# A change to a kernel

A Trainium2 kernel in raw Bass for eight cores. Each change is traced through the code before it is run; then its result is given, and at the end why.

## The inputs

From the reference program:

~~~python
D_MODEL = 1024
BATCH = 8
SEQ = 2048
DEPTH = 1
DEC_BATCH = 128
DEC_SEQ = 4
HG_HEADS = 4
HG_DK = 128
HG_DV = 128
HG_WIDTH = HG_HEADS * HG_DK
GDN_HEADS = 4
GDN_DK = 128
GDN_DV = 128
GDN_QK = GDN_HEADS * GDN_DK
GDN_V = GDN_HEADS * GDN_DV
CONV_W = 4
CONV_CH = 2 * GDN_QK + GDN_V
MEM_LEN = 256
MEM_HEADS = 4
MEM_HD = 128
MEM_WIDTH = MEM_HEADS * MEM_HD
N_BRANCH = 3
FF_RAW = -(-8 * D_MODEL // 3)
FFN_HIDDEN = -(-FF_RAW // 256) * 256
IN_WIDTH = 4 * HG_WIDTH + CONV_CH + GDN_V + 2 * GDN_HEADS + MEM_WIDTH + N_BRANCH * D_MODEL
CHUNK = 64
EPS = 1e-6
F32 = jnp.float32
def setup_inputs(seed: int = 0) -> dict:
    key = jax.random.key(seed)
    ks = iter(jax.random.split(key, 32))
    def nrm(shape, scale):
        return jax.random.normal(next(ks), shape, F32) * scale
    def gain(shape):
        return 1.0 + nrm(shape, 0.05)
    a_log = jnp.log(jax.random.uniform(next(ks), (DEPTH, GDN_HEADS), F32, 1.0, 16.0))
    dtv = jnp.exp(jax.random.uniform(next(ks), (DEPTH, GDN_HEADS), F32,
                                     math.log(1e-3), math.log(1e-1)))
    dt_bias = dtv + jnp.log(-jnp.expm1(-dtv))
    return {
        "x_prompt": nrm((BATCH, SEQ, D_MODEL), 1.0),
        "x_sample": nrm((DEC_BATCH, DEC_SEQ, D_MODEL), 1.0),
        "mem_prompt": nrm((BATCH, MEM_LEN, D_MODEL), 1.0),
        "cache_mem_k": nrm((DEPTH, DEC_BATCH, MEM_LEN, MEM_HEADS, MEM_HD), 1.0),
        "cache_mem_v": nrm((DEPTH, DEC_BATCH, MEM_LEN, MEM_HEADS, MEM_HD), 1.0),
        "state_hgrn": nrm((DEPTH, DEC_BATCH, HG_HEADS, HG_DK, HG_DV), 0.5),
        "state_gdn": nrm((DEPTH, DEC_BATCH, GDN_HEADS, GDN_DK, GDN_DV), 0.1),
        "state_gdn_conv": nrm((DEPTH, DEC_BATCH, CONV_W - 1, CONV_CH), 1.0),
        "hg_lb_logits": nrm((DEPTH + 1, HG_WIDTH), 0.5),
        "g_pre_mix": gain((DEPTH, D_MODEL)),
        "w_in": nrm((DEPTH, D_MODEL, IN_WIDTH), D_MODEL ** -0.5),
        "w_conv": nrm((DEPTH, CONV_W, CONV_CH), 0.5),
        "a_log": a_log,
        "dt_bias": dt_bias,
        "g_hg_out": gain((DEPTH, HG_WIDTH)),
        "g_gdn_out": gain((DEPTH, GDN_DV)),
        "g_mem": gain((DEPTH, D_MODEL)),
        "w_mem_kv": nrm((DEPTH, D_MODEL, 2 * MEM_WIDTH), D_MODEL ** -0.5),
        "w_br_hg": nrm((DEPTH, HG_WIDTH, D_MODEL), HG_WIDTH ** -0.5),
        "w_br_gdn": nrm((DEPTH, GDN_V, D_MODEL), GDN_V ** -0.5),
        "w_br_mem": nrm((DEPTH, MEM_WIDTH, D_MODEL), MEM_WIDTH ** -0.5),
        "w_out": nrm((DEPTH, D_MODEL, D_MODEL), D_MODEL ** -0.5),
        "g_post_mix": gain((DEPTH, D_MODEL)),
        "g_pre_ffn": gain((DEPTH, D_MODEL)),
        "w_ffn_in": nrm((DEPTH, D_MODEL, 2 * FFN_HIDDEN), D_MODEL ** -0.5),
        "w_ffn_out": nrm((DEPTH, FFN_HIDDEN, D_MODEL), FFN_HIDDEN ** -0.5),
        "g_post_ffn": gain((DEPTH, D_MODEL)),
    }
~~~

## The kernel

This version passes the check below. Parts that the changes do not touch are left out, as marked.

~~~python
import numpy as np
import ml_dtypes
import concourse.bass as bass
import concourse.mybir as mybir
from concourse.ap import AP
from concourse.bass_utils import run_bass_kernel_spmd
F32 = mybir.dt.float32
BF16 = mybir.dt.bfloat16
AF = mybir.ActivationFunctionType
ALU = mybir.AluOpType
NCORES = 8
D = 1024
# ... lines 13 to 16 left out
MEM = 256
FFH = 2816
INW = 7688
EPS = 1e-6
LN_HALF = float(np.log(0.5))
# ... lines 22 to 24 left out
def make_consts():
    c = {}
    s = np.arange(128)[:, None]
    t = np.arange(128)[None, :]
    s6 = np.arange(64)[:, None]
    t6 = np.arange(64)[None, :]
    same = s6 // 4 == t6 // 4
    def half(a):
        z = np.zeros((128, a.shape[1]), np.float32)
        z[:64] = a
        return z
    c["ident"] = np.eye(128)
# ... lines 37 to 50 stand in the diff
    c["scan_s"] = np.broadcast_to(np.arange(256)[None, :] % 4 != 0, (128, 256))
    c["cmneg"] = np.broadcast_to(-1.0 * (t6 // 4 == np.arange(16)[:, None]).reshape(1, 1024), (128, 1024))
    c["bm"] = s // 4 == np.arange(16)[None, :]
    u = np.arange(128)[None, :]
    t = np.arange(128)[:, None]
    for k in range(7):
        m = ((t >> (k + 1)) == (u >> (k + 1))) & ((t >> k) != (u >> k)) & (t > u)
        c["lm%d" % k] = m + np.eye(128)
    c["lm7"] = c["lm0"].T
# ... lines 60 to 64 left out
    arr = np.concatenate([np.asarray(a, np.float32) for a in c.values()], axis=1)
# ... lines 66 to 85 left out
def bc_mid(t_ap, n):
    return AP(t_ap.tensor, t_ap.offset, [list(t_ap.ap[0]), [0, n], list(t_ap.ap[1])])
# ... lines 88 to 103 left out
    def up(self, signal):
        stage = signal.split("_")[0] + "_" + self.name
        self.total[stage] = self.total.get(stage, 0) + 1
        if self.dry:
            sem, at = self.counts.setdefault(signal, (stage, []))
            assert sem == stage, signal
            at.append(self.total[stage])
        return self.sems[stage]
    def wait_ge(self, signal, val):
        if self.dry or val <= 0:
            return
        sem = signal
        if signal in self.counts:
            sem, at = self.counts[signal]
            val = at[val - 1]
        else:
            assert signal in self.sems or "ld" in signal or "st" in signal, signal
        if val > self.seen.get(sem, 0):
            self.h.wait_ge(self.sems[sem], val)
            self.seen[sem] = val
# ... lines 124 to 144 left out
def emit_program(counts, dry):
    nc = bass.Bass("TRN2", target_bir_lowering=False)
    S = Sems(nc)
# ... lines 148 to 184 left out
    PS = [nc.alloc_psum_tensor("psb%d" % i, [128, 512], F32) for i in range(8)]
    PSB = [p.bitcast(BF16) for p in PS]
# ... lines 187 to 189 left out
    sb = Mem(nc, SB_BASE)
# ... lines 191 to 195 left out
    def C(name, n=128, m=None):
        o, w = CONST_OFFS[name]
        return cst[0:n, o:o + (w if m is None else m)]
    ident = C("ident")
# ... lines 200 to 207 left out
    def setup_dve(e):
        h = e.h
        e.wait_ge("ld_vec", 16)
        h.tensor_tensor(out=vc("tmp4", 0, 4), in0=vc("l1", 0, 4), in1=vc("l0", 0, 4),
                        op=ALU.subtract).then_inc(e.up("su_l"), 1)
# ... lines 213 to 215 left out
        h.tensor_scalar(out=vc("tmp4", 0, 4), in0=vc("tmp4", 0, 4), scalar1=1.0, scalar2=None,
                        op0=ALU.add).then_inc(e.up("su_l"), 1)
# ... lines 218 to 220 left out
        h.tensor_scalar(out=vc("oml", 0, 4), in0=vc("lb", 0, 4), scalar1=-1.0, scalar2=1.0,
                        op0=ALU.mult, op1=ALU.add).then_inc(e.up("su_l"), 1)
# ... lines 223 to 231 left out
    def setup_act(e):
        e.wait_ge("su_l", 1)
        e.h.activation(out=vc("tmp4", 0, 4), in_=vc("tmp4", 0, 4), func=AF.Exp).then_inc(e.up("su_exp"), 1)
        e.wait_ge("ld_rows", 16)
        e.h.activation(out=rows[:, 8:16], in_=rows[:, 8:16], func=AF.Exp).then_inc(e.up("su_rows"), 1)
# ... lines 237 to 245 left out
    def norm_act(e, pre, bufs, tiles):
# ... lines 247 to 249 left out
        for r in range(n + 1):
            if r >= 1:
# ... lines 252 to 254 left out
                e.h.activation(out=stat[0:rows, 32 + t:33 + t], in_=stat[0:rows, t:t + 1], func=AF.Ln,
                               scale=1.0 / D, bias=EPS).then_inc(e.up(pre + "ln"), 1)
                e.wait_ge(pre + "ln", t + 1)
                e.h.activation(out=stat[0:rows, 64 + t:65 + t], in_=stat[0:rows, 32 + t:33 + t], func=AF.Exp,
                               scale=-0.5).then_inc(e.up(pre + "ex"), 1)
                e.wait_ge(pre + "ex", t + 1)
                e.wait_ge(pre + "tr", t - 2)
                e.h.activation(out=xs[t % 3][0:rows, :], in_=xb[t % 3][0:rows, :], func=AF.Copy,
                               scale=stat[0:rows, 64 + t:65 + t]).then_inc(e.up(pre + "xs"), 1)
# ... lines 264 to 268 left out
    def norm_pe(e, pre, bufs, tiles):
        e.wait_ge("ld_cst", 16)
        for t, (_, rows, _) in enumerate(tiles):
            e.wait_ge(pre + "xs", t + 1)
            e.wait_ge(pre + "out", t - 2)
            for k in range(8):
                ins = e.h.transpose(out=PSB[t % 3][:, k * 128:k * 128 + rows],
                                    in_=bufs[1][t % 3][0:rows, k * 128:(k + 1) * 128],
                                    identity=C("ident", rows, rows))
# ... lines 278 to 287 left out
    sb = Mem(nc, OFF_W)
# ... lines 289 to 297 left out
    glnv = sb("glnv", [128, 4, 128], F32)
# ... lines 299 to 303 left out
    qT = sb("qT", [128, 4, 128], BF16)
    knT = sb("knT", [128, 4, 128], BF16)
    vT = sb("vT", [128, 4, 128], BF16)
    sqk = sb("sqk", [128, 4, 128], BF16)
# ... lines 308 to 327 stand in the diff
    vbt_2 = [sb("vbt%d" % i, [128, 4, 128], BF16) for i in two]
    Tn = [sb("Tn%d" % i, [128, 4, 128], BF16) for i in two]
    PTb = [sb("PT%d" % i, [128, 4, 128], BF16) for i in two]
    Vb = sb("Vb", [128, 4, 128], BF16)
# ... lines 332 to 338 left out
    ogs_2 = [sb("ogs%d" % i, [128, 512], BF16) for i in two]
    hv_2 = [sb("hv%d" % i, [128, 512], BF16) for i in two]
# ... lines 341 to 343 left out
    eG_2 = [sb("heG%d" % i, [128, 4, 128], F32) for i in two]
    qt_2 = [sb("hqt%d" % i, [128, 4, 128], BF16) for i in two]
    kt_2 = [sb("hkt%d" % i, [128, 4, 128], BF16) for i in two]
    thg_2 = [sb("hthg%d" % i, [128, 512], F32) for i in two]
# ... lines 348 to 370 left out
    def h4(t, W, n=128):
        return t[0:n, :].rearrange("p (h t) -> p h t", h=4)[:, :, 0:W]
    def width(n):
        return 64 if n == 16 else 128
    def mk(name, n, m=None):
        return C(name + ("_s" if n == 16 else "_p"), width(n), m)
    HLAG = 1
    def of(pair, n):
        return pair[2 if n == 16 else n % 2]
    USES = []
    BANK = {}
    FREED = {
        "crt0": lambda n: ("a_crh", 1), "crt1": lambda n: ("a_crh", 2),
# ... lines 384 to 392 stand in the diff
    }
    def use(e, name, n):
        i = len(USES)
        if i >= 3:
            prev, m = USES[i - 3]
            e.wait_ge(*FREED[prev](m))
        USES.append((name, n))
        BANK[name, n] = i % 3
        return PS[i % 3]
    def bank(name, n):
        return PS[BANK[name, n]]
# ... lines 404 to 406 left out
        src, W = x_rows(n)
# ... lines 408 to 410 left out
        W = width(n)
# ... lines 412 to 416 left out
    def x_rs_act(e, n):
        W = width(n)
# ... lines 419 to 422 left out
        e.h.activation(out=xst[0:W, 34 + n:35 + n], in_=xst[0:W, 17 + n:18 + n], func=AF.Exp,
                       scale=-0.5).then_inc(e.up("x_rs"), 1)
    def x_xs_pool(e, n):
        W = width(n)
# ... lines 427 to 429 left out
    def x_tr_pe(e, n):
        W = width(n)
        use(e, "x", n)
        e.wait_ge("x_xs", n + 1)
        for k in range(8):
            ins = e.h.transpose(out=PSB[BANK["x", n]][:, k * 128:k * 128 + W], in_=xs[n % 2][0:W, k * 128:(k + 1) * 128],
                                identity=C("ident", W, W))
        ins.then_inc(e.up("x_tr"), 1)
    def x_out_dve(e, n):
        W = width(n)
# ... lines 440 to 446 left out
        W = width(n)
# ... lines 448 to 486 left out
        h.tensor_tensor(out=dgw[:, :, :], in0=AP(cst, CONST_OFFS["ident"][0], [[NCONST, 128], [0, 48], [1, 128]]),
                        in1=AP(vec, VC["w_conv"], [[NVEC, 128], [1, 48], [0, 128]]), op=ALU.mult)
# ... lines 489 to 496 left out
        W = width(n)
# ... lines 498 to 502 left out
    def g_exp_act(e, n):
        W = width(n)
        e.wait_ge("a_n8", n + 1)
        e.h.activation(out=l8[0:W, :], in_=n8[0:W, :], func=AF.Exp, scale=-1.0).then_inc(e.up("a_e8"), 1)
        e.wait_ge("a_e8", n + 1)
        e.h.activation(out=l8[0:W, :], in_=l8[0:W, :], func=AF.Ln, bias=1.0).then_inc(e.up("a_l8"), 1)
    def g_x8_dve(e, n):
        h = e.h
        W = width(n)
        e.wait_ge("a_pab", n + 1)
        b = bank("ab", n)
        e.wait_ge("a_gs", n)
        h.tensor_tensor(out=x8[0:W, 0:4], in0=b[0:W, 0:4], in1=rows[0:W, 0:4], op=ALU.add)
        h.tensor_scalar(out=x8[0:W, 4:8], in0=b[0:W, 4:8], scalar1=-1.0, scalar2=None, op0=ALU.mult).then_inc(e.up("a_xb"), 1)
        e.wait_ge("a_xb", n + 1)
        h.scalar_tensor_tensor(out=n8[0:W, :], in0=x8[0:W, :], scalar=-1.0, in1=x8[0:W, :], op0=ALU.mult,
                               op1=ALU.max).then_inc(e.up("a_n8"), 1)
    def g_gs_pool(e, n):
        h = e.h
        W = width(n)
        e.wait_ge("a_l8", n + 1)
        h.tensor_scalar(out=n8[0:W, :], in0=x8[0:W, :], scalar1=0.0, scalar2=None, op0=ALU.max).then_inc(e.up("a_g0"), 1)
        e.wait_ge("a_g0", n + 1)
        h.tensor_tensor(out=n8[0:W, :], in0=n8[0:W, :], in1=l8[0:W, :], op=ALU.add).then_inc(e.up("a_g1"), 1)
        e.wait_ge("a_g1", n + 1)
# ... lines 528 to 534 stand in the diff
        e.wait_ge("a_g4", n + 1)
        h.tensor_copy(out=gs[0:W, 1, :], in_=n8[0:W, :]).then_inc(e.up("a_g5"), 1)
        e.wait_ge("a_g5", n + 1)
        h.tensor_tensor(out=n8[0:W, :], in0=n8[0:W, :], in1=gs[0:W, 1, :], op=ALU.subtract).then_inc(e.up("a_g6"), 1)
        e.wait_ge("a_g6", n + 1)
        h.tensor_copy(out=gs[0:W, 2, :], in_=n8[0:W, :]).then_inc(e.up("a_gs"), 1)
    def project(e, n, g):
        h = e.h
        W = width(n)
        if n == 16 and g == 0:
            e.wait_ge("ld_crow", 16)
            for half in range(2):
                use(e, "crt%d" % half, n)
                pb = PSB[BANK["crt%d" % half, n]]
                for cc in range(6):
                    c = 6 * half + cc
                    ins = h.transpose(out=pb[:, cc * 48:(cc + 1) * 48], in_=crow[0:48, c * 128:(c + 1) * 128],
                                      identity=C("ident", 48, 48))
# ... lines 553 to 555 left out
        b = use(e, "c%d" % g, n)
# ... lines 557 to 562 left out
    def place_act(e, n, g):
# ... lines 564 to 571 left out
        if n == 16:
            h.activation(out=cx[:, 4 * g:4 * g + 4, :, 3:7],
                         in_=h4(b, 64).rearrange("p c (i t) -> p c i t", i=NS), func=AF.Copy).then_inc(e.up("a_cx"), 1)
        else:
            if n == 15:
                h.activation(out=ccv[:, 4 * g:4 * g + 4, :], in_=h4(b, 128)[:, :, 125:128],
                             func=AF.Copy).then_inc(e.up("a_ccv"), 1)
            h.activation(out=cext[:, 4 * g:4 * g + 4, 3:131], in_=h4(b, 128), func=AF.Copy).then_inc(e.up("a_cx"), 1)
    def history_dve(e):
        e.wait_ge("a_conv", 48)
        e.wait_ge("a_chd", 16)
        for half in range(2):
            e.wait_ge("a_crt", half + 1)
            src = PSB[BANK["crt%d" % half, 16]][:, 0:288].rearrange("p (c i j) -> p c i j", c=6, i=NS)
            e.h.tensor_copy(out=cx[:, 6 * half:6 * half + 6, :, 0:3], in_=src).then_inc(e.up("a_crh"), 1)
    def a_pe(e, n):
        h = e.h
        W = width(n)
        smp = n == 16
        xc = xc_3[n % 3]
        def proj4(name, col0):
            b = use(e, name, n)
            for cc in range(4):
                for k in range(8):
                    ins = h.matmul(b[:, cc * 128:cc * 128 + W], lhsT=wgd[:, k, col0 + cc * 128:col0 + (cc + 1) * 128],
                                   rhs=xc[:, k, 0:W], start=(k == 0), stop=(k == 7))
# ... lines 598 to 614 stand in the diff
            for cc in range(4):
                c = 4 * g + cc
                for j in range(4):
                    rhs = cx[:, c, :, j:j + 4] if smp else cext[:, c, j:j + W]
                    ins = h.matmul(b[:, cc * 128:cc * 128 + W], lhsT=dgw[:, j * 12 + c, :], rhs=rhs,
                                   start=(j == 0), stop=(j == 3))
            ins.then_inc(e.up("a_conv"), 1)
        if smp:
            for cb in range(3):
                b = use(e, "cv%d" % cb, n)
# ... lines 625 to 629 left out
        yield
        b = use(e, "gt", n)
        e.wait_ge("a_gs", n + 1)
        for part in range(3):
            h.matmul(b[0:W, 0:4], lhsT=mk("tri", n), rhs=gs[0:W, part, 0:4], start=(part == 0), stop=False)
# ... lines 635 to 641 stand in the diff
        b = use(e, "eb", n)
        for hd in range(4):
            for part in range(3):
                ins = h.matmul(b[:, hd * 128:hd * 128 + W], lhsT=row(part, hd, 128), rhs=mk("tri", n),
# ... lines 646 to 652 stand in the diff
        yield
        conv(2)
        yield
        yield
# ... lines 657 to 663 stand in the diff
        for hd in range(4):
            ins = h.transpose(out=PSB[BANK["vt", n]][0:W, hd * 128:(hd + 1) * 128], in_=vT[:, hd, 0:W], identity=ident)
        ins.then_inc(e.up("a_vt"), 1)
        if n < 16:
            g_ab_pe(e, n + 1)
        proj4("z", 1536).then_inc(e.up("a_pz"), 1)
        yield
        b = use(e, "ss", n)
        e.wait_ge("a_sqk", n + 1)
        for hd in range(4):
# ... lines 674 to 677 left out
        b = use(e, "kk", n)
        e.wait_ge("a_kn", n + 1)
        for hd in range(4):
# ... lines 681 to 687 left out
        for hd in range(4):
# ... lines 689 to 691 left out
        for hd in range(4):
# ... lines 693 to 698 left out
    def a_act(e, n):
        h = e.h
        W = width(n)
        smp = n == 16
        def silu(g):
            e.wait_ge("a_conv", 3 * n + g + 1)
            h.activation(out=th[:, 4 * g:4 * g + 4, 0:W], in_=h4(bank("v%d" % g, n), W), func=AF.Tanh,
                         scale=0.5).then_inc(e.up("a_th"), 1)
        if smp:
            for cb in range(3):
                e.wait_ge("a_pcv", cb + 1)
                h.activation(out=cvo[:, cb * 512:(cb + 1) * 512], in_=bank("cv%d" % cb, n)[0:64, :],
                             func=AF.Copy).then_inc(e.up("a_cvo"), 1)
        place_act(e, n, 2)
        yield
# ... lines 714 to 720 stand in the diff
        e.wait_ge("a_eb", n + 1)
# ... lines 722 to 730 stand in the diff
        if n + 2 <= 16:
            x_sq_act(e, n + 2)
        yield
        silu(2)
# ... lines 735 to 749 stand in the diff
        yield
        if n < 16:
            g_exp_act(e, n + 1)
        if n + 2 <= 16:
            x_rs_act(e, n + 2)
# ... lines 755 to 763 left out
    def a_pool(e, n):
        h = e.h
        W = width(n)
# ... lines 767 to 774 left out
        h.tensor_tensor(out=of(sqq_2, n)[:, 0:4 * W].rearrange("p (h t) -> p h t", h=4), in0=qT[:, :, 0:W],
# ... lines 776 to 779 left out
            g_gs_pool(e, n + 1)
        yield
        yield
        yield
    def a_dve(e, n):
# ... lines 785 to 791 stand in the diff
            if g == 0:
                e.wait_ge("a_sqq", n)
            h.scalar_tensor_tensor(out=dst[g][:, :, 0:W], in0=th[:, 4 * g:4 * g + 4, 0:W], scalar=1.0,
                                   in1=h4(bank("v%d" % g, n), W), op0=ALU.add, op1=ALU.mult).then_inc(e.up("a_cst"), 1)
        yield
# ... lines 797 to 807 stand in the diff
        yield
        silu(2)
        if n < 15:
            e.wait_ge("a_conv", 3 * n + 3)
            h.tensor_copy(out=cext[:, :, 0:3], in_=cext[:, :, 128:131]).then_inc(e.up("a_chd"), 1)
# ... lines 813 to 820 left out
        h.tensor_tensor(out=of(vbt_2, n)[0:W, :, :], in0=PSB[BANK["vt", n]][0:W, 0:512].rearrange("p (h d) -> p h d", h=4),
# ... lines 822 to 825 left out
        h.scalar_tensor_tensor(out=zsg[:, :, 0:W], in0=zsg[:, :, 0:W], scalar=1.0, in1=h4(bank("z", n), W),
                               op0=ALU.add, op1=ALU.mult).then_inc(e.up("a_zst"), 1)
        yield
        e.wait_ge("a_ln", n + 1)
        h.tensor_tensor(out=knT[:, :, 0:W], in0=cact[:, :, 0:W], in1=glnv[:, :, 0:W], op=ALU.mult).then_inc(e.up("a_kn"), 1)
# ... lines 831 to 841 stand in the diff
        yield
        e.wait_ge("a_kt", n + 1)
        e.wait_ge("a_eg8", n + 1)
        pb = PSB[BANK["kt", n]]
        kv = pb[0:W, 0:512].rearrange("p (h d) -> p h d", h=4)
        h.tensor_tensor(out=kbg_2[n % 2][0:W, :, :], in0=kv, in1=bc_free(eg8[0:W, 0:4], 128), op=ALU.mult)
        h.tensor_tensor(out=of(khat_2, n)[0:W, :, :], in0=kv, in1=bc_free(eg8[0:W, 4:8], 128),
# ... lines 849 to 851 left out
        h.tensor_tensor(out=of(Aqk_2, n)[0:W, :, 0:W], in0=h4(bank("qk", n), W, W), in1=D1[0:W, :, 0:W],
                        op=ALU.mult).then_inc(e.up("a_A"), 1)
        yield
    def b_pe(e, n):
        h = e.h
# ... lines 857 to 875 stand in the diff
                ins = h.matmul(PS[3 + k % 2][0:T, hd * 128:hd * 128 + T], lhsT=NT[0:T, hd, 0:T], rhs=Tn[cur][0:T, hd, 0:T])
            ins.then_inc(e.up("b_v"), 1)
            yield
            e.wait_ge("b_V", 6 * n + k)
            if k == 1:
                e.wait_ge("b_P0", n + 1)
            else:
                e.wait_ge("b_Pc", 6 * n + k - 1)
            if k < K - 1:
                for hd in range(4):
                    ins = h.matmul(PS[4 - k % 2][0:T, hd * 128:hd * 128 + T], lhsT=PTb[cur][0:T, hd, 0:T], rhs=Vb[0:T, hd, 0:T])
                ins.then_inc(e.up("b_lt"), 1)
            for hd in range(4):
                ins = h.matmul(PS[3 + k % 2][0:T, hd * 128:hd * 128 + T], lhsT=Vb[0:T, hd, 0:T], rhs=PTb[cur][0:T, hd, 0:T])
# ... lines 890 to 892 left out
        PT = PT_s if smp else PTb[cur]
        e.wait_ge("b_Pc", 6 * n + K - 1)
        e.wait_ge("b_onl", n)
        for hd in range(4):
# ... lines 897 to 903 left out
        for hd in range(4):
# ... lines 905 to 911 left out
        for hd in range(4):
            ins = h.matmul(PS[7][:, hd * 128:(hd + 1) * 128], lhsT=of(khat_2, n)[0:T, hd, :], rhs=vnew[0:T, hd, :])
        ins.then_inc(e.up("b_s"), 1)
        e.wait_ge("k_nl", n - HLAG + 1)
        for hd in range(4):
            h.matmul(PS[5][:, hd * T:(hd + 1) * T], lhsT=vnew[0:T, hd, :], rhs=of(Aqk_2, n)[0:T, hd, 0:T],
                     start=True, stop=False)
            ins = h.matmul(PS[5][:, hd * T:(hd + 1) * T], lhsT=gSbf[:, hd, :], rhs=of(qh_2, n)[:, hd, 0:T],
# ... lines 920 to 925 left out
        h.matmul(PS[7][:, 0:4 * T], lhsT=ones, rhs=sq2[:, 0:4 * T], start=True, stop=False)
        h.matmul(PS[7][:, 0:4 * T], lhsT=ones, rhs=of(sqq_2, n)[:, 0:4 * T], start=False, stop=True).then_inc(e.up("b_om"), 1)
        yield
    def b_act(e, n):
        h = e.h
        T = width(n)
# ... lines 932 to 937 stand in the diff
            yield
            nxt = 1 - cur
            if k < K - 1:
                e.wait_ge("b_lt", 5 * n + k)
                h.activation(out=Tn[nxt][0:T, :, 0:T], in_=h4(PS[4 - k % 2], T, T), func=AF.Copy).then_inc(e.up("b_Tc"), 1)
            e.wait_ge("b_lp", 6 * n + k)
            h.activation(out=(PT_s if smp else PTb[nxt])[0:T, :, 0:T], in_=h4(PS[3 + k % 2], T, T), func=AF.Copy).then_inc(e.up("b_Pc"), 1)
# ... lines 945 to 947 left out
        h.activation(out=(nwT_s if smp else nwT)[:, :, 0:T], in_=h4(PS[7], T), func=AF.Copy,
                     scale=-1.0).then_inc(e.up("b_nw"), 1)
# ... lines 950 to 953 left out
        h.activation(out=vnew[0:T, :, :], in_=h4(PS[7], 128, T), func=AF.Copy).then_inc(e.up("b_vn"), 1)
        yield
        e.wait_ge("b_o", n + 1)
        m = 4 * T
        e.wait_ge("b_S32", 4 * n + 4)
        h.activation(out=gSbf[:, :, :], in_=gS32[:, :, :], func=AF.Copy).then_inc(e.up("b_Sbf"), 1)
        h.activation(out=sq2[:, 0:m], in_=PS[5][:, 0:m], func=AF.Square, scale=1.0 / OSC).then_inc(e.up("b_os"), 1)
# ... lines 961 to 963 left out
        h.activation(out=lnv2[:, 0:m], in_=PS[7][:, 0:m], func=AF.Ln, scale=OSC * OSC / 128,
                     bias=512.0 * EPS * EPS).then_inc(e.up("b_onl"), 1)
        e.wait_ge("b_onl", n + 1)
        h.activation(out=lnv2[:, 0:m], in_=lnv2[:, 0:m], func=AF.Exp, scale=-0.5).then_inc(e.up("b_one"), 1)
        yield
    def b_dve(e, n):
        h = e.h
# ... lines 971 to 985 stand in the diff
            h.tensor_tensor(out=Vb[0:T, :, 0:T], in0=h4(PS[3 + k % 2], T, T), in1=lm(k), op=ALU.mult).then_inc(e.up("b_V"), 1)
            yield
            yield
        yield
# ... lines 990 to 994 left out
        for hd in range(4):
            h.scalar_tensor_tensor(out=gS32[:, hd, :], in0=gS32[:, hd, :], scalar=egl_2[n % 2][:, hd:hd + 1],
                                   in1=PS[7][:, hd * 128:(hd + 1) * 128], op0=ALU.mult,
                                   op1=ALU.add).then_inc(e.up("b_S32"), 1)
        yield
        m = 4 * T
# ... lines 1001 to 1006 left out
        h.scalar_tensor_tensor(out=ogs_2[n % 2][:, 0:m].rearrange("p (h t) -> p h t", h=4),
                               in0=gt1[:, 0:m].rearrange("p (h t) -> p h t", h=4), scalar=vc("gghalf"),
                               in1=of(zsg_2, n)[:, :, 0:T], op0=ALU.mult, op1=ALU.mult).then_inc(e.up("b_og"), 1)
# ... lines 1010 to 1015 left out
        W = width(n)
# ... lines 1017 to 1046 left out
    def p_act(e, n):
        h = e.h
        W = width(n)
# ... lines 1050 to 1054 left out
        h.activation(out=of(hv_2, n)[0:W, :], in_=bank("hv", n)[0:W, :], func=AF.Copy).then_inc(e.up("p_v"), 1)
# ... lines 1056 to 1059 left out
        h.activation(out=of(thg_2, n)[:, 0:m].rearrange("p (h t) -> p h t", h=4), in_=h4(bank("hg", n), W), func=AF.Tanh,
                     scale=0.5).then_inc(e.up("p_thg"), 1)
# ... lines 1062 to 1065 left out
        h.activation(out=thf[:, 0:m].rearrange("p (h t) -> p h t", h=4), in_=h4(bank("hf", n), W), func=AF.Tanh,
                     scale=0.5).then_inc(e.up("p_thf"), 1)
# ... lines 1068 to 1070 left out
        h.activation(out=thf[:, 0:m], in_=hkk[:, 0:m], func=AF.Ln, scale=-1.0, bias=1.0).then_inc(e.up("p_lf"), 1)
# ... lines 1072 to 1074 left out
        h.activation(out=of(eG_2, n)[:, :, 0:W], in_=hG[:, 0:m].rearrange("p (h t) -> p h t", h=4),
                     func=AF.Exp).then_inc(e.up("p_eG"), 1)
        h.activation(out=thf[:, 0:m], in_=hG[:, 0:m], func=AF.Exp, scale=-1.0).then_inc(e.up("p_eN"), 1)
        yield
    def p_dve(e, n):
        h = e.h
        W = width(n)
# ... lines 1082 to 1086 left out
        h.scalar_tensor_tensor(out=thg[:, 0:m].rearrange("p (h t) -> p h t", h=4),
                               in0=thg[:, 0:m].rearrange("p (h t) -> p h t", h=4), scalar=1.0,
                               in1=h4(bank("hg", n), W), op0=ALU.add, op1=ALU.mult).then_inc(e.up("p_sg"), 1)
# ... lines 1090 to 1094 left out
        for hd in range(4):
# ... lines 1096 to 1103 left out
        h.tensor_tensor_scan(out=hG[:, 0:m], data0=sc, data1=thf[:, 0:m], initial=0.0, op0=ALU.mult,
                             op1=ALU.add).then_inc(e.up("p_G"), 1)
# ... lines 1106 to 1113 left out
        W = width(n)
# ... lines 1115 to 1119 left out
        for hd in range(4):
# ... lines 1121 to 1130 left out
    def k_pe(e, n):
        h = e.h
        T = width(n)
# ... lines 1134 to 1140 left out
        for hd in range(4):
# ... lines 1142 to 1145 left out
        for hd in range(4):
# ... lines 1147 to 1153 left out
        for hd in range(4):
# ... lines 1155 to 1178 left out
        h.matmul(PS[5][:, 0:4 * T], lhsT=ones, rhs=hsq[:, 0:4 * T]).then_inc(e.up("k_om"), 1)
        yield
    def k_act(e, n):
        h = e.h
        T = width(n)
# ... lines 1184 to 1188 left out
        h.activation(out=(ktok_s if smp else ktok)[0:T, :, :], in_=PSB[BANK["hk", n]][0:T, 0:512].rearrange("p (h d) -> p h d", h=4),
                     func=AF.Copy).then_inc(e.up("k_ktok"), 1)
# ... lines 1191 to 1194 left out
        for b in range(2):
            e.wait_ge("k_S2", 2 * n + b + 1)
            h.activation(out=hSbf[:, :, :], in_=hS32[:, :, :], func=AF.Copy).then_inc(e.up("k_Sb"), 1)
# ... lines 1198 to 1207 left out
        h.activation(out=hlnv[:, 0:m], in_=PS[5][:, 0:m], func=AF.Ln, scale=1.0 / 128, bias=EPS).then_inc(e.up("k_nl"), 1)
        e.wait_ge("k_nl", n + 1)
        h.activation(out=hlnv[:, 0:m], in_=hlnv[:, 0:m], func=AF.Exp, scale=-0.5).then_inc(e.up("k_one"), 1)
        yield
    def k_dve(e, n):
        h = e.h
        T = width(n)
# ... lines 1215 to 1223 left out
        for b in range(2):
# ... lines 1225 to 1227 left out
            h.tensor_tensor(out=hS32[:, :, :], in0=hS32[:, :, :], in1=h4(PS[5], 128), op=ALU.add).then_inc(e.up("k_S1"), 1)
# ... lines 1229 to 1291 left out
    sb = Mem(nc, OFF_MRG)
# ... lines 1293 to 1296 left out
    sb = Mem(nc, 131552)
    m_bufs = ([sb("mxt%d" % i, [128, D], F32) for i in range(2)], mxs, mxs, mnst)
    OFF_STREAM = 143840
    sb = Mem(nc, OFF_STREAM)
# ... lines 1301 to 1347 left out
    SC = 128.0 ** -0.5
# ... lines 1349 to 1415 left out
        for hd in range(4):
# ... lines 1417 to 1428 left out
    def kv_act(e):
# ... lines 1430 to 1435 left out
        for hd in range(4):
            e.wait_ge("m_pk", hd + 1)
            h.activation(out=KT[:, hd, :], in_=PS[hd % 2][:, 0:MEM], func=AF.Copy).then_inc(e.up("m_kt"), 1)
        for mt in range(2):
            for kv in range(2):
                e.wait_ge("m_pkv", 2 * mt + kv + 1)
                h.activation(out=kvo[:, kv, mt, :], in_=PS[2 + kv][:, :], func=AF.Copy).then_inc(e.up("m_kvo"), 1)
    def kv_dve(e):
# ... lines 1444 to 1452 left out
        h.tensor_copy(out=bmf[:, :], in_=C("bm")).then_inc(e.up("m_z"), 1)
# ... lines 1454 to 1502 left out
        W = gw(g)[1]
# ... lines 1504 to 1537 left out
    def merge_out_act(e, i):
        t0, W = gw(i // 8)
        e.wait_ge("g_ad", 2 * i + 2)
        e.h.activation(out=mrgT[:, i % 8, t0:t0 + W], in_=acc[i % 2][:, 0:W], func=AF.Copy, scale=0.5).then_inc(e.up("g_mo"), 1)
    def merge_act(e, g):
        h = e.h
        W = gw(g)[1]
        for fc in range(8):
            i = 8 * g + fc
            for b in range(3):
# ... lines 1548 to 1551 left out
                h.activation(out=thb[par][:, 0:W], in_=PS[par][:, 0:W], func=AF.Tanh, scale=0.5).then_inc(e.up("g_th"), 1)
# ... lines 1553 to 1557 left out
    def merge_dve(e, g):
        h = e.h
        W = gw(g)[1]
        for fc in range(8):
            i = 8 * g + fc
            for b in range(3):
# ... lines 1564 to 1574 left out
                h.scalar_tensor_tensor(out=dst[:, 0:W], in0=thb[par][:, 0:W], scalar=1.0, in1=PS[2 + par][:, 0:W],
                                       op0=ALU.add, op1=ALU.mult).then_inc(e.up("g_st"), 1)
                yield
    def merge_pool(e, g):
        h = e.h
        W = gw(g)[1]
        for fc in range(8):
            i = 8 * g + fc
            yield
            for b in (1, 2):
# ... lines 1585 to 1587 left out
                h.tensor_tensor(out=acc[i % 2][:, 0:W], in0=acc[i % 2][:, 0:W], in1=term[t % 2][:, 0:W],
                                op=ALU.add).then_inc(e.up("g_ad"), 1)
# ... lines 1590 to 1631 left out
    def mem_act(e, g):
        h = e.h
        for heads in mem_steps(g):
            for hd, j, r in heads:
                if r == 0:
                    e.wait_ge("m_q", j + 1)
                    e.wait_ge("m_s", j - 1)
                    h.activation(out=mqT[j % 2][:, :], in_=mb("q", j)[:, 0:256], func=AF.Copy,
                                 scale=-SC).then_inc(e.up("m_qT"), 1)
# ... lines 1641 to 1648 left out
                if r == 5:
                    e.wait_ge("m_tr", j + 1)
                    e.wait_ge("m_o", j - 1)
                    h.activation(out=ET[j % 2][:, :, :].rearrange("p c t -> p (c t)"), in_=mbb("t", j)[:, 0:512],
                                 func=AF.Copy).then_inc(e.up("m_ET"), 1)
# ... lines 1654 to 1697 left out
    def hst_act(e, u):
        h = e.h
        for r in range(10):
            if r < 2:
                e.wait_ge("ld_hs", 16 * (u + 1))
                e.wait_ge("bs_o", u)
                for ii in (2 * r, 2 * r + 1):
                    h.activation(out=S0bf[:, ii, :, :], in_=hS0[:, ii, :, :], func=AF.Copy).then_inc(e.up("ks_c"), 1)
            elif r < 4:
# ... lines 1707 to 1712 left out
                for ii in (2 * r - 4, 2 * r - 3):
                    i = 4 * u + ii
                    h.activation(out=hvm[0:64, ii, :], in_=hv_2[2][0:64, :], func=AF.Copy,
                                 scale=bmf[0:64, i:i + 1]).then_inc(e.up("ks_vm"), 1)
            elif r == 4:
                e.wait_ge("ks_o", u + 1)
                h.activation(out=oSh[:, :, 16 * u:16 * u + 16], in_=mb("ho", u)[:, 0:64].rearrange("p (h t) -> p h t", h=4),
                             func=AF.Copy).then_inc(e.up("ks_oc"), 1)
            yield
    def hst_dve(e, u):
        h = e.h
        for r in range(10):
            if 5 <= r < 9:
# ... lines 1726 to 1728 left out
                h.tensor_tensor(out=hS0[:, r - 5, :, :], in0=hS0[:, r - 5, :, :], in1=h4(mb("hs", i), 128),
                                op=ALU.add).then_inc(e.up("ks_a"), 1)
# ... lines 1731 to 1783 left out
    def gst_act(e, u):
# ... lines 1785 to 1787 left out
        for r in range(13):
# ... lines 1789 to 1798 left out
            elif 5 <= r < 7:
                e.wait_ge("bs_tr", u + 1)
                e.wait_ge("bs_S", 4 * u)
                for ii in (2 * r - 10, 2 * r - 9):
                    i = 4 * u + ii
                    h.activation(out=gvnm[0:64, ii, :], in_=mbb("gt", u)[0:64, 0:512], func=AF.Copy,
                                 scale=bmf[0:64, i:i + 1]).then_inc(e.up("bs_vm"), 1)
# ... lines 1806 to 1819 left out
                h.tensor_tensor(out=gS0[:, r - 9, :, :], in0=gS0[:, r - 9, :, :], in1=h4(mb("gs", i), 128),
                                op=ALU.add).then_inc(e.up("bs_add"), 1)
# ... lines 1822 to 1838 left out
        for hd in range(4):
# ... lines 1840 to 2024 left out
    sb = Mem(nc, OFF_STREAM)
# ... lines 2026 to 2082 left out
    def out_act(e):
# ... lines 2084 to 2086 left out
        for r in range(18):
            if r < 17:
# ... lines 2089 to 2096 left out
                h.activation(out=ostat[0:rows, 40 + r:41 + r], in_=ostat[0:rows, 40 + r:41 + r], func=AF.Ln,
                             scale=1.0 / D, bias=EPS).then_inc(e.up("o_r1"), 1)
                e.wait_ge("o_r1", r + 1)
                h.activation(out=ostat[0:rows, 40 + r:41 + r], in_=ostat[0:rows, 40 + r:41 + r], func=AF.Exp,
                             scale=-0.5).then_inc(e.up("o_rs"), 1)
            if r >= 1:
# ... lines 2103 to 2108 left out
                h.activation(out=ostat[0:rows, 80 + t:81 + t], in_=ostat[0:rows, 60 + t:61 + t], func=AF.Ln,
                             scale=1.0 / D, bias=EPS).then_inc(e.up("o_r2"), 1)
                e.wait_ge("o_r2", t + 1)
                h.activation(out=ostat[0:rows, 80 + t:81 + t], in_=ostat[0:rows, 80 + t:81 + t], func=AF.Exp,
                             scale=-0.5).then_inc(e.up("o_rt"), 1)
                e.wait_ge("o_rt", t + 1)
                e.wait_ge("o_tr", t - 1)
                h.activation(out=ohs[t % 2][0:rows, :], in_=hall[0:rows, t, :], func=AF.Copy,
                             scale=ostat[0:rows, 80 + t:81 + t]).then_inc(e.up("o_hs"), 1)
# ... lines 2118 to 2142 left out
    sb = Mem(nc, OFF_H)
# ... lines 2144 to 2151 left out
    sb = Mem(nc, SB_BASE)
# ... lines 2153 to 2353 left out
def kernel(**inputs):
# ... lines 2355 to 2392 left out
    R = res.results
    yp = np.stack([R[c]["y_prompt"] for c in range(NCORES)], 0)
    ys = np.concatenate([R[c]["y_sample"].reshape(NS, TS, D) for c in range(NCORES)], 0)
    mk = np.stack([R[c]["new_mem_k"].reshape(MEM, 4, 128) for c in range(NCORES)], 0)[None]
# ... lines 2397 to 2404 left out
~~~

## The check

Each version is built for the chip and then run in the instruction-level simulator with its race detector on. The run must end, and the outputs must be finite and agree with the reference within bounds. A version can fail by a data race, a semaphore race, a deadlock, NaN or inf, wrong values, a read of memory that it has not written, or a refusal by the build. The simulator fills memory that was never written with NaN and refuses most reads of bytes that still belong to an earlier tile.

## Change 1, to the kernel above

~~~diff
--- before.py
+++ after.py
@@ -37,14 +37,12 @@
     c["ones"] = np.ones((128, 128))
     c["tri_p"] = s <= t
     c["gt_p"] = s > t
-    c["ntri_p"] = -1.0 * (s <= t)
-    c["neg_p"] = np.where(s <= t, 0.0, -30000.0)
-    c["negs_p"] = np.where(s < t, 0.0, -30000.0)
+    c["capq_p"] = np.where(s <= t, 0.0, -30000.0)
+    c["capn_p"] = np.where(s > t, 0.0, 30000.0)
     c["tri_s"] = half((s6 <= t6) & same)
     c["gt_s"] = half((s6 > t6) & same)
-    c["ntri_s"] = half(-1.0 * ((s6 <= t6) & same))
-    c["neg_s"] = half(np.where((s6 <= t6) & same, 0.0, -30000.0))
-    c["negs_s"] = half(np.where((s6 < t6) & same, 0.0, -30000.0))
+    c["capq_s"] = half(np.where((s6 <= t6) & same, 0.0, -30000.0))
+    c["capn_s"] = half(np.where((s6 > t6) & same, 0.0, 30000.0))
     c["maskH_p"] = (s <= t) & (s // 64 == t // 64)
     c["maskH_s"] = half((s6 <= t6) & same)
     c["scan_p"] = np.broadcast_to(np.arange(512)[None, :] % 64 != 0, (128, 512))
@@ -308,20 +306,21 @@
     eGbc = sb("eGbc", [128, 4, 128], F32)
     D1 = sb("D1", [128, 4, 128], F32)
     T1 = sb("T1", [128, 4, 128], BF16)
-    NTr = sb("NTr", [128, 4, 128], BF16)
+    NT = sb("NT", [128, 4, 128], BF16)
     x8 = sb("x8", [128, 8], F32)
     n8 = sb("n8", [128, 8], F32)
     l8 = sb("l8", [128, 8], F32)
     r8 = sb("r8", [128, 8], F32)
     gs = sb("gs", [128, 3, 8], BF16)
     eg8 = sb("eg8", [128, 8], F32)
+    gcol = sb("gcol", [128, 12], F32)
     hb = sb("hb", [128, 4], F32)
     two = range(2)
     sqq_2 = [sb("sqq%d" % i, [128, 512], BF16) for i in two]
     egl_2 = [sb("egl%d" % i, [128, 4], F32) for i in two]
     qh_2 = [sb("qh%d" % i, [128, 4, 128], BF16) for i in two]
     zsg_2 = [sb("zsg%d" % i, [128, 4, 128], F32) for i in two]
-    NT_2 = [sb("NT%d" % i, [128, 4, 128], BF16) for i in two]
+    NN_2 = [sb("NN%d" % i, [128, 4, 128], BF16) for i in two]
     Aqk_2 = [sb("Aqk%d" % i, [128, 4, 128], BF16) for i in two]
     kbg_2 = [sb("kbg%d" % i, [128, 4, 128], BF16) for i in two]
     khat_2 = [sb("khat%d" % i, [128, 4, 128], BF16) for i in two]
@@ -384,9 +383,8 @@
         "c0": lambda n: ("a_cx", 3 * n + 1), "c1": lambda n: ("a_cx", 3 * n + 2), "c2": lambda n: ("a_cx", 3 * n + 3),
         "cv0": lambda n: ("a_cvo", 1), "cv1": lambda n: ("a_cvo", 2), "cv2": lambda n: ("a_cvo", 3),
         "v0": lambda n: ("a_cst", 3 * n + 1), "v1": lambda n: ("a_cst", 3 * n + 2), "v2": lambda n: ("a_cst", 3 * n + 3),
-        "z": lambda n: ("a_zst", n + 1), "ab": lambda n: ("a_xb", n + 1), "gt": lambda n: ("a_eg8", n + 1),
-        "ss": lambda n: ("a_lnr", n + 1), "eb": lambda n: ("a_eGbc", n + 1), "dd": lambda n: ("a_D", n + 1),
-        "t1": lambda n: ("a_T1", n + 1), "kk": lambda n: ("a_NTr", n + 1), "qk": lambda n: ("a_A", n + 1),
+        "z": lambda n: ("a_zst", n + 1), "ab": lambda n: ("a_xb", n + 1), "gt": lambda n: ("a_gc", n + 1),
+        "ss": lambda n: ("a_lnr", n + 1), "eb": lambda n: ("a_xN", n + 1), "kk": lambda n: ("a_Nr", n + 1), "qk": lambda n: ("a_A", n + 1),
         "kt": lambda n: ("a_kbt", n + 1), "vt": lambda n: ("a_vbt", n + 1), "x": lambda n: ("x_out", n + 1),
         "hv": lambda n: ("p_v", n + 1), "hf": lambda n: ("p_thf", n + 1), "hg": lambda n: ("p_sg", n + 1),
         "hq": lambda n: ("p_qt", n + 1), "hk": lambda n: ("k_ktok", n + 1),
@@ -528,7 +526,7 @@
         e.wait_ge("a_hb", n)
         h.tensor_tensor(out=r8[0:W, :], in0=n8[0:W, :], in1=rows[0:W, 8:16], op=ALU.mult).then_inc(e.up("a_g2"), 1)
         e.wait_ge("a_g2", n + 1)
-        e.wait_ge("a_pt1", n)
+        e.wait_ge("a_eb", n)
         h.tensor_copy(out=gs[0:W, 0, :], in_=r8[0:W, :]).then_inc(e.up("a_g3"), 1)
         e.wait_ge("a_g3", n + 1)
         h.tensor_tensor(out=n8[0:W, :], in0=r8[0:W, :], in1=gs[0:W, 0, :], op=ALU.subtract).then_inc(e.up("a_g4"), 1)
@@ -598,17 +596,6 @@
             return ins
         def row(part, col, m):
             return AP(gs, part * 8 + col, [[24, W], [0, m]])
-        def decays(name, neg):
-            b = use(e, name, n)
-            for hd in range(4):
-                o = b[0:W, hd * 128:hd * 128 + W]
-                for part in range(3):
-                    h.matmul(o, lhsT=row(part, hd, W), rhs=mk("tri", n), start=(part == 0), stop=False)
-                    h.matmul(o, lhsT=mk("ntri", n), rhs=row(part, hd, W), start=False, stop=False)
-                    if name == "t1":
-                        h.matmul(o, lhsT=row(part, 4 + hd, W), rhs=C("ident", W, W), start=False, stop=False)
-                ins = h.matmul(o, lhsT=C("ident", W, W), rhs=mk(neg, n), start=False, stop=True)
-            ins.then_inc(e.up("a_p" + name), 1)
         def conv(g):
             b = use(e, "v%d" % g, n)
             e.wait_ge("a_cx", 3 * n + g + 1)
@@ -635,7 +622,9 @@
         for part in range(3):
             h.matmul(b[0:W, 0:4], lhsT=C("ident", W, W), rhs=gs[0:W, part, 4:8], start=False, stop=(part == 2))
         for part in range(3):
-            ins = h.matmul(b[0:W, 4:8], lhsT=mk("gt", n), rhs=gs[0:W, part, 0:4], start=(part == 0), stop=(part == 2))
+            h.matmul(b[0:W, 4:8], lhsT=mk("gt", n), rhs=gs[0:W, part, 0:4], start=(part == 0), stop=(part == 2))
+        for part in range(3):
+            ins = h.matmul(b[0:W, 8:12], lhsT=mk("tri", n), rhs=gs[0:W, part, 0:4], start=(part == 0), stop=(part == 2))
         ins.then_inc(e.up("a_gt"), 1)
         conv(0)
         yield
@@ -646,7 +635,6 @@
                                start=(part == 0), stop=(part == 2))
         ins.then_inc(e.up("a_eb"), 1)
         yield
-        decays("dd", "neg")
         yield
         conv(1)
         yield
@@ -657,7 +645,6 @@
         if n < 16:
             x_tr_pe(e, n + 1)
         yield
-        decays("t1", "negs")
         yield
         use(e, "vt", n)
         e.wait_ge("a_cst", 3 * n + 3)
@@ -714,7 +701,10 @@
         e.wait_ge("a_gt", n + 1)
         e.wait_ge("a_kbt", n)
         e.wait_ge("a_vbt", n)
-        h.activation(out=eg8[0:W, :], in_=bank("gt", n)[0:W, 0:8], func=AF.Exp).then_inc(e.up("a_eg8"), 1)
+        e.wait_ge("a_xN", n)
+        h.activation(out=gcol[0:W, :], in_=bank("gt", n)[0:W, 0:12], func=AF.Copy).then_inc(e.up("a_gc"), 1)
+        e.wait_ge("a_gc", n + 1)
+        h.activation(out=eg8[0:W, :], in_=gcol[0:W, 0:8], func=AF.Exp).then_inc(e.up("a_eg8"), 1)
         h.activation(out=hb[0:W, :], in_=r8[0:W, 4:8], func=AF.Exp, bias=LN_HALF).then_inc(e.up("a_hb"), 1)
         silu(0)
         yield
@@ -722,9 +712,8 @@
         e.wait_ge("a_qh", min(n, 16))
         h.activation(out=(eGbc_s if smp else eGbc)[:, :, 0:W], in_=h4(bank("eb", n), W), func=AF.Exp).then_inc(e.up("a_eGbc"), 1)
         yield
-        e.wait_ge("a_pdd", n + 1)
-        e.wait_ge("a_A", n)
-        h.activation(out=D1[0:W, :, 0:W], in_=h4(bank("dd", n), W, W), func=AF.Exp).then_inc(e.up("a_D"), 1)
+        e.wait_ge("a_xD", n + 1)
+        h.activation(out=D1[0:W, :, 0:W], in_=D1[0:W, :, 0:W], func=AF.Exp).then_inc(e.up("a_D"), 1)
         yield
         silu(1)
         yield
@@ -735,15 +724,16 @@
         yield
         yield
         yield
-        e.wait_ge("a_pt1", n + 1)
-        e.wait_ge("a_NTr", n)
-        h.activation(out=T1[0:W, :, 0:W], in_=h4(bank("t1", n), W, W), func=AF.Exp).then_inc(e.up("a_T1"), 1)
+        e.wait_ge("a_xN", n + 1)
+        e.wait_ge("a_Nr", n)
+        h.activation(out=T1[0:W, :, 0:W], in_=glnv[0:W, :, 0:W], func=AF.Exp, scale=-1.0).then_inc(e.up("a_T1"), 1)
         yield
         e.wait_ge("a_pz", n + 1)
         e.wait_ge("b_og", n - 1)
         h.activation(out=of(zsg_2, n)[:, :, 0:W], in_=h4(bank("z", n), W), func=AF.Tanh, scale=0.5).then_inc(e.up("a_zt"), 1)
         yield
         e.wait_ge("a_ss", n + 1)
+        e.wait_ge("a_T1", n + 1)
         h.activation(out=glnv[:, :, 0:W], in_=h4(bank("ss", n), W), func=AF.Ln, bias=4.0 * EPS).then_inc(e.up("a_lnr"), 1)
         e.wait_ge("a_lnr", n + 1)
         h.activation(out=glnv[:, :, 0:W], in_=glnv[:, :, 0:W], func=AF.Exp, scale=-0.5).then_inc(e.up("a_ln"), 1)
@@ -785,7 +775,7 @@
         h = e.h
         W = width(n)
         smp = n == 16
-        zsg, NT = of(zsg_2, n), NT_2[n % 2]
+        zsg, NN = of(zsg_2, n), NN_2[n % 2]
         dst = (qT, cact, vT)
         def silu(g):
             e.wait_ge("a_th", 3 * n + g + 1)
@@ -797,11 +787,23 @@
         yield
         silu(0)
         yield
+        b = bank("eb", n)
+        e.wait_ge("a_eb", n + 1)
+        e.wait_ge("a_eGbc", n + 1)
+        e.wait_ge("a_A", n)
+        for hd in range(4):
+            ins = h.scalar_tensor_tensor(out=D1[0:W, hd, 0:W], in0=b[0:W, hd * 128:hd * 128 + W],
+                                         scalar=gcol[0:W, 8 + hd:9 + hd], in1=mk("capq", n), op0=ALU.subtract, op1=ALU.min)
+        ins.then_inc(e.up("a_xD"), 1)
+        e.wait_ge("a_kn", n)
+        for hd in range(4):
+            ins = h.scalar_tensor_tensor(out=glnv[0:W, hd, 0:W], in0=b[0:W, hd * 128:hd * 128 + W],
+                                         scalar=gcol[0:W, hd:hd + 1], in1=mk("capn", n), op0=ALU.subtract, op1=ALU.max)
+        ins.then_inc(e.up("a_xN"), 1)
         yield
         yield
         silu(1)
         yield
-        e.wait_ge("a_eGbc", n + 1)
         h.tensor_tensor(out=of(qh_2, n)[:, :, 0:W], in0=qT[:, :, 0:W], in1=(eGbc_s if smp else eGbc)[:, :, 0:W], op=ALU.mult)
         if not smp:
             h.tensor_copy(out=egl_2[n % 2][:, :], in_=eGbc[:, :, 127]).then_inc(e.up("a_qh"), 1)
@@ -831,11 +833,11 @@
         yield
         e.wait_ge("a_kk", n + 1)
         e.wait_ge("a_T1", n + 1)
-        h.scalar_tensor_tensor(out=NTr[0:W, :, 0:W], in0=h4(bank("kk", n), W, W), scalar=-1.0, in1=T1[0:W, :, 0:W],
-                               op0=ALU.mult, op1=ALU.mult).then_inc(e.up("a_NTr"), 1)
-        e.wait_ge("a_NTr", n + 1)
-        h.tensor_tensor(out=NT[0:W, :, 0:W], in0=NTr[0:W, :, 0:W], in1=bc_mid(C("ident", W, W), 4),
-                        op=ALU.add).then_inc(e.up("a_NT"), 1)
+        h.scalar_tensor_tensor(out=NN[0:W, :, 0:W], in0=h4(bank("kk", n), W, W), scalar=-1.0, in1=T1[0:W, :, 0:W],
+                               op0=ALU.mult, op1=ALU.mult).then_inc(e.up("a_Nr"), 1)
+        e.wait_ge("a_Nr", n + 1)
+        h.tensor_tensor(out=NN[0:W, :, 0:W], in0=NN[0:W, :, 0:W], in1=bc_mid(C("ident", W, W), 4),
+                        op=ALU.add).then_inc(e.up("a_N"), 1)
         yield
         if n == 15:
             history_dve(e)
@@ -857,19 +859,20 @@
         T = width(n)
         smp = n == 16
         K = 2 if smp else 7
-        NT = NT_2[n % 2]
-        yield
-        e.wait_ge("a_NT", n + 1)
+        NN = NN_2[n % 2]
+        yield
+        e.wait_ge("a_N", n + 1)
         e.wait_ge("b_Tc", 5 * n)
-        e.wait_ge("b_T0", n)
+        e.wait_ge("b_Pc", 6 * n)
         for hd in range(4):
-            ins = h.transpose(out=PSB[3][0:T, hd * 128:hd * 128 + T], in_=NT[0:T, hd, 0:T], identity=C("ident", T, T))
-        ins.then_inc(e.up("b_l0"), 1)
+            ins = h.transpose(out=PSB[3][0:T, hd * 128:hd * 128 + T], in_=NN[0:T, hd, 0:T], identity=C("ident", T, T))
+        ins.then_inc(e.up("b_nt"), 1)
         yield
         cur = 0
         for k in range(1, K):
             if k == 1:
                 e.wait_ge("b_T0", n + 1)
+                e.wait_ge("b_NT", n + 1)
             else:
                 e.wait_ge("b_Tc", 5 * n + k - 1)
             for hd in range(4):
@@ -932,6 +935,9 @@
         smp = n == 16
         K = 2 if smp else 7
         yield
+        e.wait_ge("b_nt", n + 1)
+        h.activation(out=NT[0:T, :, 0:T], in_=PSB[3][0:T, 0:512].rearrange("p (h t) -> p h t", h=4)[:, :, 0:T],
+                     func=AF.Copy).then_inc(e.up("b_NT"), 1)
         yield
         cur = 0
         for k in range(1, K):
@@ -971,15 +977,15 @@
         T = width(n)
         smp = n == 16
         K = 2 if smp else 7
-        NT = NT_2[n % 2]
+        NN = NN_2[n % 2]
         def lm(k):
             return bc_mid(C("lm%d" % k, T, T), 4)
         yield
-        e.wait_ge("a_NT", n + 1)
-        h.tensor_tensor(out=PTb[0][0:T, :, 0:T], in0=NT[0:T, :, 0:T], in1=lm(7), op=ALU.mult).then_inc(e.up("b_P0"), 1)
-        e.wait_ge("b_l0", n + 1)
-        h.tensor_tensor(out=Tn[0][0:T, :, 0:T], in0=PSB[3][0:T, 0:512].rearrange("p (h t) -> p h t", h=4)[:, :, 0:T],
-                        in1=lm(0), op=ALU.mult).then_inc(e.up("b_T0"), 1)
+        e.wait_ge("a_N", n + 1)
+        h.tensor_tensor(out=Tn[0][0:T, :, 0:T], in0=NN[0:T, :, 0:T], in1=lm(0), op=ALU.mult).then_inc(e.up("b_T0"), 1)
+        e.wait_ge("b_NT", n + 1)
+        h.tensor_tensor(out=PTb[0][0:T, :, 0:T], in0=PSB[3][0:T, 0:512].rearrange("p (h t) -> p h t", h=4)[:, :, 0:T],
+                        in1=lm(7), op=ALU.mult).then_inc(e.up("b_P0"), 1)
         yield
         for k in range(1, K):
             e.wait_ge("b_v", 6 * n + k)
~~~

### Trace

1. Hunks in diff order.
 - Constants: `ntri`, `neg` and `negs` go; `capq` (0 / -30000) and `capn` (0 / +30000) come, in `_p` and `_s`.
 - Buffers: `NTr` becomes single `NT`; `NT_2` becomes `NN_2`; `gcol` [128,12] F32 is new.
 - `FREED`: gt by `a_gc`, eb by `a_xN`, kk by `a_Nr`; dd and t1 go.
 - Pool: the guard on `gs` moves from `a_pt1` to `a_eb`.
 - `a_pe`: `decays` goes; gt gains columns 8:12.
 - `a_act`: `gcol` copy, `eg8` from `gcol`, D1 exp in place, T1 from `glnv`.
 - `a_dve`: `a_xD` and `a_xN` from bank eb; NN in place.
 - `b_pe`, `b_act`, `b_dve`: the transpose now makes NT by ACT; T0 comes from NN and P0 from PSB[3].

2. Do the decays keep their values? eb uses `row(part, hd, 128)` as lhsT and `mk("tri", n)` as rhs, so every partition holds G[t]. Gt columns 8:12, with lhsT tri, hold G[p]. The old dd gave G[t]-G[p] with mask s<=t. The new `subtract` then `min` with `capq` gives min(G[t]-G[p], 0) for p<=t and -30000 elsewhere. G falls, so the clamp changes nothing beyond rounding. Exp gives the old D1.

3. T1 was G[t]-G[s]+l[t], s<t, with t on the free axis. NN has t on the partition. Gt columns 0:4 are G[p]+l[p], the row sums plus the `ident` term. `glnv` = max(G[f]-G[p]-l[p], 0) for p>f, and 30000 elsewhere. `n8` is a softplus and `hb` is exp(r8+ln ½), beta/2, so l<=0 and the argument is never negative. `scale=-1.0` restores the sign, and exp(-30000) is 0. The kk operands are not printed; a Gram matrix of `knT` is symmetric, so the transposed product needs no change there.

4. Sample tile n=16: W=64, `mk` takes 64 rows, and `capq_s` and `capn_s` are 64 wide through `half`. In0 `b[0:64, hd*128:hd*128+64]`, in1 and out are all [64,64].

5. Operand rules: each new `scalar_tensor_tensor` has one PSUM tensor (b), one SBUF tensor (mk) and an fp32 [W,1] pointer scalar, all starting at partition 0. The Trainium skill's PSUM page allows VectorE one PSUM tensor input, so these are legal. Outputs are SBUF fp32.

6. Gt accumulation: three groups share one bank, each opening with `start` after the previous one closed. A first matmul clears written bits, not data, so the finished columns 0:4 and 4:8 stay. The ACT copy reads 0:12 after `a_gt`, which rides on the last of them.

7. `gcol`: who writes it before the DVE reads? The ACT writes under `a_gc`, then emits `a_eg8`, `a_hb`, `a_th`, `a_eGbc`. The DVE waits `a_eGbc`, n+1. `up` gives all `a_` signals of one engine one semaphore with running totals, so that value includes `a_gc`. Rewriting at n+1 waits `a_xN`, n+1 on that tile, after the last DVE read. `eg8` waits `a_gc` on its own engine.

8. Bank eb is read by ACT (`a_eGbc`) and DVE. Could they collide? DVE's `e.wait_ge("a_eGbc", n + 1)` separates them, and reuse waits `a_xN`, which comes after both reads. The removed `a_eGbc` wait before `qh` is covered by this earlier one on the same engine.

9. D1: DVE overwrites it after `a_A`, n, the previous tile's last shown reader. ACT waits `a_xD` and exponentiates. Does the Aqk product see the result? Its immediate waits are left out, but DVE has already waited `a_T1`, n+1, later in the same ACT count than `a_D`. That orders it.

10. `glnv` now has two lives. DVE writes for n after `a_kn`, n, the previous tile's knT product. ACT reads it for T1 after `a_xN`. The Ln overwrites only after `e.wait_ge("a_T1", n + 1)`. DVE's knT waits `a_ln`. At n=0 the first write precedes the first read. T1 itself waits `a_Nr`, n.

11. `gs`: removed readers are dd and t1; those left on PE are the gt matmuls and eb. `a_eb` is on the last eb matmul and PE matmuls complete in program order (TensorE page), so `a_eb`, n covers the earlier gt reads of that tile.

12. `NN`: Nr and the identity add are ordered by `a_Nr`. Readers are the PE transposes and DVE T0. Tile n reuses the slot of n-2; `b_dve(n-2)` waited `b_NT`, which follows `b_nt`, so the transposes there were done. That `b_dve(n-2)` precedes this on the DVE queue rests on the unprinted interleaving, but the old NT had the same depth with later PE readers.

13. T0 no longer waits for the transpose. Is Tn[0] still being read from tile n-1? For K=7, cur is 0 at k=1,3,5, so the last read of Tn[0] is `b_v` at k=5. `b_dve(n-1)` waits `b_v` up to 6(n-1)+6. ACT's last write to Tn[0], at k=4, precedes that read through `b_Tc`. Both are closed for n=1 and n=16 alike.

14. PTb[0] ends tile n-1 as the final PT, read by PE after the loop. P0 now waits `b_NT`, which follows `b_nt`, issued on PE after those matmuls; in-order completion covers them.

15. PSB[3]: at k=6 PS[3] held `b_v` and `b_lp`, freed by `b_Pc`, 6n; the transpose waits `b_Tc`, 5n and `b_Pc`, 6n. ACT reads under `b_nt`, and DVE reads only after `b_NT`, so no bank conflict. The k=1 `b_v` goes to PS[4]; PS[3] is next written by `b_lt`, after `b_P0`. At n=16, K=2, no `b_lt` runs; `b_lp` goes to PS[4] and still waits `b_P0`.

16. NT is single. ACT writes after `b_nt`, n+1, which follows all NT matmuls of n-1 on PE. PE reads after the added `b_NT` wait at k=1. Its value is NN transposed, so `lhsT=NT` multiplies by NN, as before.

17. Cycles: ACT eb (step 2), DVE `a_xD` (step 3), ACT D1 (step 3) run forward. DVE P0 needs ACT NT, which needs PE `b_nt`, which needs DVE `a_N` of an earlier pass. With two bank uses fewer per tile, most bank waits come later in PE order; eb alone is held longer, until `a_xN`, which needs only ACT's eb exp and older work. The driver's order of generators is left out; a consistent order in which each increment comes before its waits gives no cycle.

18. Space: 48 bytes per partition are added, and constant columns shrink. No growth concern.

19. Weighing: every new name has a writer before its reader, and each removed wait has a replacement or no reader left. The riskiest new access is the double use of `glnv`, closed by `e.wait_ge("a_T1", n + 1)` and `e.wait_ge("a_kn", n)`. What remains is the unprinted interleaving, where a hang would be the first suspect. The forecast is a pass.

Verdict before the run: it passes the check (chance of passing: 84 in 100).

### Result

The version passed the check.

## Why change 1 passed

A near version failed with a data race:

~~~text
PsumBankConflict: PSUM bank conflict (core 0): DVE READ(psb1) and the earlier Activation READ(psb1) both use PSUM bank 1, partitions 0-31, and nothing orders them: the earlier instruction is Activation instruction #18 and engine DVE is only synchronized with Activation instructions through #17.
Prior Instruction I-17059 : ACT Activation out=[dt.float32@eGbc_67_set:[[512, 128], [1, 512]]] in=[dt.float32@psb1_set:[[512, 128], [1, 512]], 0, 1, 0] func=ActivationFunctionType.Exp  update:S[a_act]++1
[cut]
~~~

From that version to this one:

~~~diff
--- before.py
+++ after.py
@@ -734,4 +734,5 @@
         yield
         e.wait_ge("a_ss", n + 1)
+        e.wait_ge("a_T1", n + 1)
         h.activation(out=glnv[:, :, 0:W], in_=h4(bank("ss", n), W), func=AF.Ln, bias=4.0 * EPS).then_inc(e.up("a_lnr"), 1)
         e.wait_ge("a_lnr", n + 1)
@@ -789,5 +790,5 @@
         b = bank("eb", n)
         e.wait_ge("a_eb", n + 1)
-        e.wait_ge("a_gc", n + 1)
+        e.wait_ge("a_eGbc", n + 1)
         e.wait_ge("a_A", n)
         for hd in range(4):
@@ -796,5 +797,4 @@
         ins.then_inc(e.up("a_xD"), 1)
         e.wait_ge("a_kn", n)
-        e.wait_ge("a_eGbc", n + 1)
         for hd in range(4):
             ins = h.scalar_tensor_tensor(out=glnv[0:W, hd, 0:W], in0=b[0:W, hd * 128:hd * 128 + W],
@@ -984,5 +984,5 @@
         e.wait_ge("a_N", n + 1)
         h.tensor_tensor(out=Tn[0][0:T, :, 0:T], in0=NN[0:T, :, 0:T], in1=lm(0), op=ALU.mult).then_inc(e.up("b_T0"), 1)
-        e.wait_ge("b_nt", n + 1)
+        e.wait_ge("b_NT", n + 1)
         h.tensor_tensor(out=PTb[0][0:T, :, 0:T], in0=PSB[3][0:T, 0:512].rearrange("p (h t) -> p h t", h=4)[:, :, 0:T],
                         in1=lm(7), op=ALU.mult).then_inc(e.up("b_P0"), 1)
~~~

The new risk is that bank `eb` gains a second reader. ACT still runs its Exp of `eb` into `eGbc`, and DVE now reads the same bank to build D1 and `glnv`. What keeps them apart is `e.wait_ge("a_eGbc", n + 1)`, placed before the first DVE read.

The near version waited there on `a_gc`, and put the `a_eGbc` wait only between the D1 loop and the `glnv` loop. Its message names the Exp from psb1 into `eGbc_67_set` as Activation instruction #18, with DVE synchronized only through #17. After the `gcol` copy, ACT issues `eg8`, `hb` and silu(0)'s Tanh, then this Exp; DVE's waits on `a_gc` and, in silu(0), `a_th` stop just short of it. The DVE instruction is cut off, so it is likely the first D1 `scalar_tensor_tensor`.

The deciding rule stands in the message and on the Trainium skill's PSUM page: two engines on one bank and quadrant collide, read against read included. In the starting kernel the DVE did not read `eb`; it read only `eGbc`, after `a_eGbc`.

The near version's `b_nt` wait before P0 left the same kind of pair on PSB[3]; whether the detector would report it is not run.

On a chip. No chip run of this version is shown, and a pass in the simulator leaves that open.

The trace in hindsight. The forecast was right. Step 8 decided it: it asked whether ACT and DVE could collide on `eb` and closed that with the `a_eGbc` wait, the line that the near version placed too late, after the D1 loop. Step 15 closed the like pair on PSB[3], and step 10 closed `glnv`.

Step 3 rests on left-out lines for the sign of `rows` and for the kk operands. Steps 12 and 17 rest on the unprinted interleaving of the generators. The pass settles these doubts in the simulator: no race, no hang, and values within bounds.

To carry over. When a change makes a second engine read a PSUM bank, check that its wait covers the other engine's last read of that bank, not merely the write or an earlier increment on the same semaphore.
